# A change to a kernel

A Trainium2 kernel in raw Bass. Each change is traced through the code before it is run; then its result is given, and at the end why.

## The inputs

From the reference program:

~~~python
D_MODEL = 1024
BATCH = 1
SEQ = 256
DEPTH = 2
D_CONV = D_MODEL
CONV_GROUPS = 8
SHORT_CONV_K = 3
D_RNN = D_MODEL
RNN_HEADS = 4
RNN_HEAD_DIM = D_RNN // RNN_HEADS
RNN_CONV_K = 4
LRU_C = 8.0
N_BRANCH = 2
D_FF = 2816
D_IN = 3 * D_CONV + 2 * D_RNN + N_BRANCH * D_MODEL
SPLITS = (D_CONV, 2 * D_CONV, 3 * D_CONV, 3 * D_CONV + D_RNN, 3 * D_CONV + 2 * D_RNN)
ALPHA = (2.0 * DEPTH) ** 0.25
BETA = (8.0 * DEPTH) ** -0.25
LN_EPS = 1e-5
CTX_LEN = 256
GRID_W = 64
NORM_EPS = 1e-6
HY_WIDTH = 1024
HY_SHORT = 3
HY_EMB = 33
HY_BANDS = (HY_EMB - 1) // 2
HY_HIDDEN = 64
HY_TARGET = 1e-2
HY_SHORT_DECAY_PCT = 0.3
HY_LONG_DECAY_PCT = 1.5
ATT_HEADS = 8
ATT_KV_HEADS = 2
HEAD_DIM = 128
ATT_WIDTH = ATT_HEADS * HEAD_DIM
Q_BLOCK = 128
ROPE_THETA = 10000.0
EVEN_MIX = HY_WIDTH + ATT_WIDTH
EVEN_SPLITS = (3 * HY_WIDTH, HY_WIDTH, ATT_WIDTH, ATT_KV_HEADS * HEAD_DIM, ATT_KV_HEADS * HEAD_DIM, ATT_WIDTH)
EVEN_IN = sum(EVEN_SPLITS)
ML_HEADS = 8
ML_QK = 128
ML_V = 256
def setup_inputs(seed=0):
    out = dict(first_inputs(seed))
    for name, value in second_inputs(seed + 1).items():
        if name != "x":
            out[name + "_2"] = value
    return out
def setup_inputs(seed=0):
    import zlib
    import numpy as np
    out = dict(_drawn_inputs(seed))
    spreads = {}
    factors = {'b_merge': 4.488,
     'rc_b': 3.362,
     'rg_b': 8.0,
     'g_pre_2': 3.146,
     'g_post_2': 3.855,
     'e_conv_b_2': 5.447,
     'e_filt_freq_2': 8.0,
     'e_q_norm_2': 8.0,
     'e_k_norm_2': 8.0,
     'o_conv_b_2': 60.568,
     'o_head_norm_2': 23.979}
    for name, (base, spread) in spreads.items():
        noise = np.random.default_rng([zlib.crc32(name.encode()), seed]).standard_normal(out[name].shape)
        drawn = base * np.exp(spread * noise) if base else spread * noise
        out[name] = jnp.asarray(drawn.astype(out[name].dtype))
    for name, factor in factors.items():
        out[name] = (out[name] * factor).astype(out[name].dtype)
    return out
~~~

## The kernel

This version passes the check below. Parts that the changes do not touch are left out, as marked.

~~~python
from contextlib import ExitStack
import concourse.bass as bass
import numpy as np
from concourse import mybir
F32 = mybir.dt.float32
I32 = mybir.dt.int32
F32R = mybir.dt.float32r
ACT = mybir.ActivationFunctionType
ALU = mybir.AluOpType
P = 128
D = 1024
KT = D // P
SEQ = 256
# ... lines 14 to 33 left out
LCOL = {}
# ... lines 35 to 39 left out
LCOLS = _at
# ... lines 41 to 44 left out
ROWS = 2 * SEQ
GRID_W = 64
# ... lines 47 to 51 left out
ML_HEADS, ML_V = 8, 256
# ... lines 53 to 87 left out
def number_blocks():
    block, half, n, h = {}, {}, 0, 0
# ... lines 90 to 108 left out
    slot, before, after, last = {}, {}, {}, {}
# ... lines 110 to 152 left out
        if place in MOD_GROUPS:
# ... lines 154 to 232 left out
def build(nc, weights, mods, cols, lnrows, consts, cols2, hy_consts, filt, gate_w, ctx_rows, x, out):
    plan = plan_banks()
    n_blocks = weights.shape[0]
    with ExitStack() as ctx:
# ... lines 237 to 242 left out
        def place(name, shape, dt=F32, offset=None):
            if offset is None:
                offset = at[0]
                at[0] += -(-4 * int(np.prod(shape[1:])) // 32) * 32
            return nc.alloc_sbuf_tensor_at(name, shape, dt, offset=offset)
# ... lines 248 to 280 left out
        arena_at = at[0]
        arena = place("arena", [P, (SBUF_END - arena_at) // 32 * 8])
        x2_hi = place("x2_hi", [P, KT, ROWS], F32R, xt_at)
        xt = place("xt", [P, KT, ROWS], F32, arena_at)
        x2_lo = place("x2_lo", [P, KT, ROWS], F32R, arena_at)
        gt_hi = place("gt_hi", [P, FT, SEQ], F32R, arena_at)
        gt_lo = place("gt_lo", [P, FT, SEQ], F32R, arena_at + 4 * FT * SEQ)
        top = [0]
        def part(n, *dims):
            view = arena[:, top[0]:top[0] + n]
            top[0] += n
            if len(dims) == 2:
                view = view.rearrange("p (a b) -> p a b", a=dims[0])
            return view
        top[0] = 2 * FT * SEQ
        warm = arena[:, 0:512]
        sg = part(1024, 2, 512)
        top[0] = 0
        c_sb = part(512, 2, SEQ)
        ctmp = part(1024, 4, SEQ)
        ut_at, ut = arena_at + 4 * top[0], part(2048, KT, SEQ)
        xct_at, xct = arena_at + 4 * top[0], part(2048, KT, SEQ)
        th_i_at, th_i = arena_at + 4 * top[0], part(2048, KT, SEQ)
        th_r_at, th_r = arena_at + 4 * top[0], part(2048, KT, SEQ)
        a_t_at, a_t = arena_at + 4 * top[0], part(2048, KT, SEQ)
        gy_at, gy = arena_at + 4 * top[0], part(2048, KT, SEQ)
        th_g_at, th_g = arena_at + 4 * top[0], part(4096, 2 * KT, SEQ)
        ut_hi = place("ut_hi", [P, KT, SEQ], F32R, arena_at + 4 * top[0])
# ... lines 309 to 314 left out
        mt_hi = place("mt_hi", [P, KT, SEQ], F32R, th_r_at)
        mt_lo = place("mt_lo", [P, KT, SEQ], F32R, xct_at)
        second = KT * ROWS
        top[0] = second
        mixt_at, mixt = arena_at + 4 * top[0], part(2 * KT * ROWS, 2 * KT, ROWS)
        heads_at = top[0]
# ... lines 321 to 323 left out
        tail = top[0]
        prod = part(8 * P).rearrange("p (c k w n) -> p c k w n", c=2, k=2, w=2)
        unfolded = part(2 * SEQ, 2, SEQ)
        top[0] = heads_at
        window = part(2 * D, 2, D)
        f_abs = window
        filt_sb = place("filt_sb", [P, FILTCOLS], F32, arena_at + 4 * top[0])
        f_mag = part(2 * D, 2, D)
        top[0] = FT * SEQ * 2
        sin_out, sin_in = ([part(SEQ) for _ in range(2)] for _ in range(2))
        mod_at = (SBUF_END - arena_at) // 32 * 8 - 512
        mod_rows = arena[0:98, mod_at:mod_at + 2 * P].rearrange("p (m n) -> p m n", m=2)
        mod_w = [arena[:, at_:at_ + BLK].rearrange("p (k n) -> p k n", k=KT)
                 for at_ in (2 * FT * SEQ + 1024, 2 * FT * SEQ + 1024 + BLK)]
# ... lines 338 to 342 left out
        mixt_hi = place("mixt_hi", [P, 2 * KT, ROWS], F32R, xt_at)
        mixt_lo = place("mixt_lo", [P, 2 * KT, ROWS], F32R, mixt_at)
        top[0] = second + KT * ROWS
        pad = part(3 * 2 * (SEQ + 2)).rearrange("p (c w n) -> p c w n", c=3, w=2)
        conved = part(3 * ROWS, 3, ROWS)
        hy_g = part(ROWS)
        assert top[0] <= heads_at
        hy_gt = place("hy_gt", [P, 4, P], F32, cv_at)
        z512 = z[:].rearrange("p r (h n) -> p (r h) n", h=2)
        top[0] = heads_at
        k_t = part(KV_HEADS * ROWS, KV_HEADS, ROWS)
        v_sb = part(4 * 256, 4, 256)
        q_sb = part(2 * ROWS, 2, ROWS)
        p_sb = part(2 * ROWS, 2, ROWS)
        q_sq = z512[:, 3, :]
        pt_sb = part(6 * SEQ, 6, SEQ)
        th_a = part(2 * ROWS, 2, ROWS)
# ... lines 360 to 365 left out
        twice = [slice(HY_HIDDEN * j, HY_HIDDEN * (j + 1)) for j in range(2)]
        hy_w3 = [filt_sb[rows_, SEQ + 2 * HY_HIDDEN:FILTCOLS - 4] for rows_ in twice]
        hyf = filt_sb[:, FILTCOLS - 4:FILTCOLS]
        top[0] = second
        mt2_at, mt2 = arena_at + 4 * top[0], part(2 * KT * SEQ, 2 * KT, SEQ)
        mt2_lo = place("mt2_lo", [P, 2 * KT, SEQ], F32R, mt2_at)
        g_at = arena_at + 4 * top[0]
        g_i, g_b, g_c, g_m, g_t, g_u = (part(ROWS) for _ in range(6))
        hi_parts = ((6, g_at), (4, bcast_at + 4 * D), (4, cv_at), (2, z_at + 4 * 3 * 512))
# ... lines 375 to 387 left out
        assert top[0] >= heads_at
        dec_at, dec = arena_at + 4 * top[0], part(2 * 4 * SEQ).rearrange("p (d k t) -> p d k t", d=2, k=4)
        gw = place("gw", [P, KT, P], F32, dec_at)
        gw_lo = place("gw_lo", [P, KT, P], F32R, dec_at)
        gw_hi = place("gw_hi", [P, KT, P], F32R, dec_at + 4 * KT * P)
# ... lines 393 to 400 stand in the diff
        z_ml = part(2 * SEQ, 2, SEQ)
        den = part(32)
        banks = ctx.enter_context(nc.psum_tensor("banks", [P, 8, 512], F32))
        yacc = banks[:, 4:8, :].rearrange("p (r h) n -> p r (h n)", r=RT)
        wt_in = [sem(f"wt_in{s}") for s in range(RING)]
        full = [sem(f"full{b}") for b in range(8)]
        free = [sem(f"free{b}") for b in range(8)]
# ... lines 408 to 424 left out
        m_done = sem("m_done")
        names = ("ctx_in", "hy_in", "gw_in", "cond_done", "unfolded", "mod_a", "mod_b", "var_done", "dev_done", "ssq_done", "gain_done", "gcol_done",
                 "sin_in", "sin_out", "f_done", "abs_in", "abs_out", "conv_done", "copied", "th_done", "hg_in",
                 "prod_done", "mix_done", "sq_done", "root2", "kn_done", "k_done", "qg_done", "rope_done", "row_ok",
# ... lines 429 to 435 stand in the diff
        out_done = sem("out_done")
        block = ctx.enter_context(nc.Block())
        def uses_before(i, key):
            if key[0] == "layer":
                bank, n, _ = plan["layer", i][key[1:]]
                return bank, n
            bank, n, per = plan[key[0]][key[1:]]
# ... lines 443 to 458 left out
        def norm_col(name, l, n, k):
            at_ = l * LCOLS + LCOL[name] + 8 * n + k
            return colsb[:, at_:at_ + 1]
# ... lines 462 to 490 left out
        def second_used(eng, h):
# ... lines 492 to 504 left out
            elif kind == "qkv":
                filled(eng, rest[0], "ml", *(("k",), ("v", 1))[side])
            else:
                filled(eng, rest[0], "ml", "oz"[side])
# ... lines 509 to 531 left out
        def _(sp):
# ... lines 533 to 546 left out
            for r in range(RT):
                for half in range(2):
                    cols_ = slice(half * 512, (half + 1) * 512)
                    sp.wait_ge(S2["out_ready"], 2 * r + half + 1)
                    sp.dma_start(out[:, r * P:(r + 1) * P, cols_].rearrange("o p d -> p (o d)"), xrow[:, r, cols_])\
# ... lines 552 to 554 left out
        def _(pool):
# ... lines 556 to 571 left out
            def load_rows(l, n):
                if 3 * l + n:
                    pool.wait_ge(S2["rows_ok"], 3 * l + n)
# ... lines 575 to 609 left out
        def _(pe):
# ... lines 611 to 744 left out
            def rows(l, n, src_hi, src_lo, kind, *key, halves, depth, ready, between=None):
                def products(h, r, u, low):
                    _, hi, lo = half_views(h)
                    half, k = (u0[h] + u) // depth, (u0[h] + u) % depth
# ... lines 749 to 753 left out
                    if low and k == depth - 1:
                        mm.then_inc(full[4 + 2 * r + half], 1)
# ... lines 756 to 785 left out
            def filters(q):
# ... lines 787 to 798 left out
                elif q in (4, 5):
                    t = q - 4
                    pe.wait_ge(S2["sin_out"], 2)
                    for c in range(4):
                        b = use("f3", t, c)
                        group(banks[:, b, :], [(sin_out[1][twice[c % 2], t * P:(t + 1) * P],
                                                hy_w3[c % 2][:, c * 512:(c + 1) * 512])],
                              done=b)
# ... lines 807 to 825 left out
            def group(out, pairs, done=None):
                for n, (lhs, rhs) in enumerate(pairs):
                    mm = nc.tensor.matmul(out, lhs, rhs, start=n == 0, stop=n == len(pairs) - 1)
                if done is not None:
                    mm.then_inc(full[done], 1)
                return mm
# ... lines 832 to 875 left out
            def tile_t(out, h, t, cols_n=ROWS, c0=0, ready=None):
                _, hi, lo = half_views(h)
                part_, cols_ = slice(t * P, (t + 1) * P), slice(c0, c0 + cols_n)
# ... lines 879 to 908 left out
            def turn_all(src):
                for r in range(4):
                    pe.wait_ge(S2[("row_act", "row_dve")[r % 2]], r // 2 + 1)
# ... lines 912 to 917 left out
            def turn_segment(w):
                for r in range(2):
                    pe.wait_ge(S2[("row_act", "row_dve")[r]], 2 + w + 1)
# ... lines 921 to 1037 left out
            def out_half(seg, kind, j, side, s_hi, s_lo, tiles, key, ready):
# ... lines 1039 to 1043 left out
                def products(r, u, low):
                    k = k0 + u
                    rows_ = slice(r * P, (r + 1) * P)
                    out_ = banks[:, plan[seg]["y", *key(h, r)][0], :]
# ... lines 1048 to 1052 left out
                if last:
# ... lines 1054 to 1056 left out
                    for r in range(tiles):
# ... lines 1058 to 1060 left out
                        mm.then_inc(full[plan[seg]["y", *key(h, r)][0]], 1)
# ... lines 1062 to 1074 left out
            def even_half(j, side):
                out_half("even_y", "ey", j, side, lambda k, rows_: mixt_hi[:, k, rows_],
                         lambda k, rows_: mixt_lo[:, k, rows_], 4, lambda h, r: (h, r),
                         lambda k: pe.wait_ge(S2["mix_split"], k + 1))
# ... lines 1079 to 1083 left out
            for t in range(2):
                pe.wait_ge(S2["sq_done"], t + 1)
                b = take(pe, 0, "kv", "kss", t)
                group(banks[:, b, :], [(ones, th_a[:, t, :])], done=b)
# ... lines 1088 to 1090 left out
            for t in range(2):
                pe.wait_ge(S2["kn_done"], t + 1)
                b = take(pe, 0, "kv", "kr", t)
                group(banks[:, b, 0:SEQ], [(perm, k_t[:, t, 0:SEQ])], done=b)
# ... lines 1095 to 1123 left out
            pe.wait_ge(S2["gw_split"], 1)
            def gate_columns(b, w):
                cols_ = slice(w * SEQ, (w + 1) * SEQ)
                out = banks[:, b, cols_]
                for k in range(KT):
                    if k % 2 == 0:
                        pe.wait_ge(S2["x2_hi"], KT + 4 * w + k // 2 + 1)
                    nc.tensor.matmul(out, gw_hi[:, k, :], x2_hi[:, k, cols_], start=k == 0, stop=False)
                    nc.tensor.matmul(out, gw_lo[:, k, :], x2_hi[:, k, cols_], start=False, stop=False)
                for k in range(KT):
                    if k % 2 == 0:
                        pe.wait_ge(S2["x2_split"], KT + 4 * w + k // 2 + 1)
                    mm = nc.tensor.matmul(out, gw_hi[:, k, :], x2_lo[:, k, cols_], start=False, stop=k == KT - 1)
                return mm
            def queries(i):
                b = take(pe, i, "ml", "q")
                tile_t(banks[:, b, 0:SEQ], HALF_OF[DEPTH, "qkv", i, 0], 0, SEQ).then_inc(full[b], 1)
            def keys(i):
                b = take(pe, i, "ml", "k")
                tile_t(banks[:, b, :], HALF_OF[DEPTH, "qkv", i, 0], 1).then_inc(full[b], 1)
            def value_tile(i, r):
                b = take(pe, i, "ml", "v", r // 2) if r % 2 == 0 else plan["ml"]["v", r // 2][0]
# ... lines 1146 to 1148 left out
            def output_gates(i):
                b = take(pe, i, "ml", "o")
                for r in range(RT):
                    mm = tile_r(banks[:, b, r * ML_V:(r + 1) * ML_V], HALF_OF[DEPTH, "oz", i, 0], r)
                mm.then_inc(full[b], 1)
                b = take(pe, i, "ml", "z")
# ... lines 1155 to 1160 left out
            keys_bank, first_keys = take(pe, 0, "ml", "k"), HALF_OF[DEPTH, "qkv", 0, 0]
# ... lines 1162 to 1165 left out
            tile_t(banks[:, keys_bank, SEQ:ROWS], first_keys, 1, SEQ, SEQ).then_inc(full[keys_bank], 1)
# ... lines 1167 to 1190 left out
            def odd_half(j, side):
                out_half("odd_y", "oy", j, side, lambda k, rows_: mt2_hi[k // 2][:, k % 2, rows_],
                         lambda k, rows_: mt2_lo[:, k, rows_], RT, lambda h, r: (r, h),
                         lambda k: pe.wait_ge(S2["mt_split"], k // 2 + 1))
            for i in range(ML_HEADS):
                if i:
                    output_gates(i)
                for d in range(2):
                    take(pe, i, "ml", "mb", d)
                for d, c0 in ((0, SEQ), (1, 0)):
                    b = plan["ml"]["mb", d][0]
                    sel = ident[32 * d:32 * d + 32, 32 * d + i:32 * d + i + 1].to_broadcast([32, P])
                    group(banks[:, b, d * SEQ:(d + 1) * SEQ], [(sel, g_m[32 * d:32 * d + 32, c0:c0 + SEQ])], done=b)
                pe.wait_ge(S2["qk_done"], i + 1)
                for half in range(2):
                    b = take(pe, i, "ml", "s", half)
                    for j in range(2):
                        kt = 2 * (1 - half) + j
                        mm = group(banks[:, b, j * SEQ:(j + 1) * SEQ], [(k_ml[:, kt * P:(kt + 1) * P], q_ml[:])])
                    mm.then_inc(full[b], 1)
                if i + 1 < ML_HEADS:
# ... lines 1212 to 1214 left out
                    pe.wait_ge(S2["gcol_done"], 2)
                    for h in range(2):
                        gain_rows(take(pe, 0, "tail", "gg", h), 1, 0, h)
                    odd_half(0, 0)
# ... lines 1219 to 1231 stand in the diff
                else:
                    odd_half(0, 1)
                    odd_half(1, 0)
                pe.wait_ge(S2["hn_done"], 2 * i + 2)
                b = take(pe, i, "ml", "t")
# ... lines 1237 to 1244 left out
        def _(act):
# ... lines 1246 to 1298 left out
            def copy(dst, src, then=None, func=ACT.Copy, **kw):
                x = nc.scalar.activation(dst, src, func, **kw)
                if then is not None:
                    x.then_inc(then, 1)
# ... lines 1303 to 1410 left out
            def dev_copy(dst, var, n):
                act.wait_ge(S2["root_in"], n)
# ... lines 1413 to 1436 left out
            act.wait_ge(S2["root_x"], 1)
# ... lines 1438 to 1458 left out
            for i in range(KT):
# ... lines 1460 to 1477 left out
                copy(unfolded[:, 0, :], banks[:, b, SEQ:ROWS])
# ... lines 1479 to 1506 left out
            def weights_exp(h, rows_):
                for r in rows_:
                    act.wait_ge(S2["p_done"], 4 * h + r + 1)
                    b = plan["heads"]["s", r][0]
                    n = ROWS if r < RT else SEQ
# ... lines 1512 to 1558 left out
            for j in range(3):
                for side in range(0 if j else 1, 2):
                    after(DEPTH, "ey", j, side)
                if j == 1:
                    act.wait_ge(S2["gw_in"], 16)
                    copy(gw_hi[:], gw[:], S2["gw_hi"])
# ... lines 1565 to 1576 left out
            act.wait_ge(S2["root_x"], 2)
            copy(yrow[:, 0, :], xrow[:, 0, :], S2["row_act"], scale=rs[:, 6:7])
            act.wait_ge(S2["gain_done"], 2)
            def segment(w):
                cols_ = slice(w * SEQ, (w + 1) * SEQ)
                for q in range(4):
                    if q % 2 == 0:
                        b = filled(act, 0, "odd", "pre", w, q)
                        for k in (2 * q, 2 * q + 1):
                            x = A.activation(xt[:, k, cols_], banks[:, b, (k % 2) * SEQ:(k % 2 + 1) * SEQ], ACT.Identity,
# ... lines 1587 to 1591 left out
                    copy(x2_hi[:, 2 * q:2 * q + 2, cols_], xt[:, 2 * q:2 * q + 2, cols_], S2["x2_hi"])
# ... lines 1593 to 1596 left out
            act.wait_ge(S2["root_x"], 3)
            copy(yrow[:, 2, :], xrow[:, 2, :], S2["row_act"], scale=rs[:, 30:31])
# ... lines 1599 to 1607 left out
            def ml_in(i):
                b = filled(act, i, "ml", "q")
                act.wait_ge(S2["qk_conv"], i + 1)
                copy(q_pad[:, 1:1 + SEQ], banks[:, b, 0:SEQ], free[b])
                b = filled(act, i, "ml", "k")
                copy(k_pad[:, :, 1:1 + SEQ], banks[:, b, :].rearrange("p (w n) -> p w n", w=2), free[b])
                if i == 0:
                    b = filled(act, 0, "odd", "gq")
                    copy(g_b[0:32, 0:SEQ], banks[0:32, b, SEQ:ROWS])
                    copy(g_b[0:32, SEQ:ROWS], banks[0:32, b, 0:SEQ])
                    copy(g_b[32:64, :], banks[32:64, b, :])
                    A.drain().then_inc(S2["gate_rows"], 1)
                    act.sem_inc(free[b], 1)
                    ml_silu(0)
# ... lines 1622 to 1628 stand in the diff
                copy(z512[:, 0, 0:SEQ], q_ml[:], None, ACT.Tanh, scale=0.5)
                copy(z512[:, 1, :], k_ml[:], S2["qk_th"], ACT.Tanh, scale=0.5)
            def ml_gates(i):
                b = filled(act, i, "ml", "o")
                copy(o_ml[:].rearrange("p a b -> p (a b)"), banks[:, b, :], free[b], ACT.Tanh, scale=0.5)
                if i < ML_HEADS - 1:
                    after(DEPTH, "oz", i, 0)
                if i == 0:
                    act.wait_ge(S2["gate_ab"], 2)
                    copy(g_u[0:64, 0:SEQ], g_u[0:64, SEQ:ROWS], S2["em_in"], ACT.Exp, scale=-1.0)
                b = filled(act, i, "ml", "z")
                copy(z_ml[:].rearrange("p a b -> p (a b)"), banks[:, b, :], S2["ml_th"], ACT.Tanh, scale=0.5)
            def mix_rounded(i):
                act.wait_ge(S2["t_done"], 2 * i + 2)
                copy(mt2_hi[i], mt2[:, 2 * i:2 * i + 2, :], S2["mt_hi"])
            for i in range(ML_HEADS):
# ... lines 1645 to 1654 left out
                if i == ML_HEADS - 1:
                    after(DEPTH, "oz", i, 0)
                mb_banks = [filled(act, i, "ml", "mb", d) for d in range(2)]
# ... lines 1658 to 1660 left out
                for d in range(2):
                    b = mb_banks[d]
                    mb = banks[:, b, d * SEQ:(d + 1) * SEQ]
                    for kt in range(2):
                        copy(dec[:, d, kt, :], mb, None, ACT.Exp, scale=-1.0, bias=ml_c[:, MLC + 4 * d + kt:MLC + 4 * d + kt + 1])
                    kt, r = (0, 1) if d == 0 else (1, 0)
                    copy(dec[:, d, 2 + kt, r * P:(r + 1) * P], banks[:, b, d * SEQ + r * P:d * SEQ + (r + 1) * P], None,
                         ACT.Exp, scale=-1.0, bias=ml_c[:, MLC + 4 * d + 2 + kt:MLC + 4 * d + 3 + kt])
                for d in range(2):
                    for r in range(2):
# ... lines 1671 to 1676 stand in the diff
                for d in range(2):
                    for r in range(RT):
                        b = filled(act, i, "ml", "n", d, r)
                        copy(den[:, 2 * d + r:2 * d + r + 1], banks[:, b, ML_V:ML_V + 1], S2["den_in"])
                act.wait_ge(S2["ml_ss_in"], i + 1)
                for r in range(RT):
                    copy(p_ml[:, 0, 0, :], h_ml[:, r, :], S2["ml_ss"], ACT.Square, accum_out=den[:, 16 + r:17 + r])
                    A.drain()
            for j in range(3):
                for side in range(2):
                    after(DEPTH, "oy", j, side)
                if j == 0:
                    mix_rounded(ML_HEADS - 1)
# ... lines 1690 to 1696 left out
        def _(dve):
            v = nc.vector
            def features_lo(l, n, split):
                for b in range(4):
                    dve.wait_ge(x_hi_done, 8 * split + 2 * b + 2)
                    x = banks[:, b, :]
                    if l is not None:
                        x = z512[:, b, :]
                        for k in (2 * b, 2 * b + 1):
                            half = slice((k % 2) * SEQ, (k % 2 + 1) * SEQ)
                            v.tensor_scalar(x[:, half], banks[:, b, half], norm_col("ln_g", l, n, k),
                                            norm_col("ln_b", l, n, k), ALU.mult, ALU.add)
                        v.drain()
                    v.tensor_tensor(x_lo[:, 2 * b:2 * b + 2, :].rearrange("p k n -> p (k n)"), x,
                                    x_hi[:, 2 * b:2 * b + 2, :].rearrange("p k n -> p (k n)").bitcast(F32),
                                    ALU.subtract).then_inc(free[b], 1)
            def flat(t):
                return t.rearrange("p a b -> p (a b)")
            def mod_add(group):
                b = filled(dve, *mod_key("mcol", group))
                for i, m in enumerate(MOD_SETS[group]):
# ... lines 1718 to 1732 left out
            def sine_angle(n, key):
# ... lines 1734 to 1740 left out
                v.tensor_scalar(w_, w_, MAGIC, None, ALU.subtract)
                for part_ in TWO_PI_PARTS:
                    v.drain()
                    v.scalar_tensor_tensor(u, w_, -part_, u, ALU.mult, ALU.add)
                v.drain()
                v.tensor_scalar(u, u, PI_BELOW, -PI_BELOW, ALU.min, ALU.max).then_inc(S2["sin_in"], 1)
            def filters(q):
# ... lines 1748 to 1751 left out
                elif q in (4, 5):
                    t = q - 4
                    for c in range(4):
                        b = filled(dve, DEPTH - 1, "layer", "f3", t, c)
                        cols_ = slice((c % 2) * 512, (c % 2 + 1) * 512)
                        dst = (f_sum, window)[c // 2]
                        v.tensor_tensor(dst[:, t, cols_], window[:, t, cols_], banks[:, b, :], ALU.mult)\
                            .then_inc(free[b], 1)
                elif q == 6:
# ... lines 1761 to 1763 left out
                    v.tensor_tensor(flat(f_dif[:]), flat(f_sum[:]), flat(window[:]), ALU.subtract)
# ... lines 1765 to 1775 left out
            def weights_lo(h):
                dve.wait_ge(w_hi_done, h + 1)
                raw, hi, lo = half_views(h)
                v.tensor_tensor(lo, raw, hi.bitcast(F32), ALU.subtract).then_inc(w_lo_done, 1)
# ... lines 1780 to 1795 left out
            def row_sum(l, n, r, half, alpha):
                cols_ = slice(half * 512, (half + 1) * 512)
                b = filled(dve, l, "layer", "y", n, r, half)
                v.scalar_tensor_tensor(z[:, r, cols_], xrow[:, r, cols_], alpha, banks[:, b, :], ALU.mult, ALU.add)\
                    .then_inc(free[b], 1)
                v.drain()
                v.bn_stats(stats[:, r, half, :], z[:, r, cols_])
# ... lines 1803 to 1805 left out
            def norm(l, n, alpha, eps):
                for r in range(RT):
# ... lines 1808 to 1816 left out
                    if (l, n) != (DEPTH - 1, 2):
# ... lines 1818 to 1824 left out
                        if r == 0:
                            v.tensor_scalar(xrow[:, r, :], z[:, r, :], mv[:, r, 0:1], y, ALU.subtract, ALU.mult)                                .then_inc(norm_done, 1)
                        else:
                            for half in range(2):
                                cols_ = slice(half * 512, (half + 1) * 512)
                                v.tensor_scalar(xrow[:, r, cols_], z[:, r, cols_], mv[:, r, 0:1], y, ALU.subtract,
# ... lines 1831 to 1834 left out
                    halves = [slice(half * 512, (half + 1) * 512) for half in range(2)]
                    def centred(c0, n_cols):
                        cols_ = slice(c0, c0 + n_cols)
                        v.scalar_tensor_tensor(xrow[:, r, cols_], z[:, r, cols_], mv[:, r, 0:1], bcast[:, 0, cols_],
                                               ALU.subtract, ALU.mult)
# ... lines 1840 to 1856 left out
            def row_gained(l, n, r, step):
# ... lines 1858 to 1862 left out
                if r + step == 2:
                    x.then_inc(S2["rows_ok"], 1)
                    v.drain()
            def ffn(l, f):
                for j in range(FJ):
# ... lines 1868 to 1879 left out
                    v.tensor_tensor(lo, s, hi.bitcast(F32), ALU.subtract).then_inc(free[b], 1)
# ... lines 1881 to 1939 left out
            for l in range(DEPTH):
# ... lines 1941 to 1948 left out
                for h in range(HEADS):
                    two = slice(2 * h, 2 * h + 2)
# ... lines 1951 to 1977 left out
                    split(xc_hi[:, two, :], xc_lo[:, two, :], xct[:, two, :]).then_inc(xc_done, 1)
# ... lines 1979 to 1985 left out
                    split(ut_hi[:, two, :], ut_lo[:, two, :], ut[:, two, :]).then_inc(S2["ut_done"], 1)
# ... lines 1987 to 1989 left out
                for h in range(HEADS):
# ... lines 1991 to 1994 left out
                    two = slice(2 * h, 2 * h + 2)
# ... lines 1996 to 2034 left out
                for q in range(2):
                    for side in range(2):
                        b = filled(dve, l, "layer", "or", q, side)
                        k = 4 * q + 2 * side
                        two = slice(k, k + 2)
# ... lines 2040 to 2045 left out
                        split(mt_hi[:, two, :], mt_lo[:, two, :], mt[:, two, :]).then_inc(m_done, 1)
# ... lines 2047 to 2060 left out
            def root_of(y, v_, d, u, n):
                v.tensor_scalar(u, v_, -0.5, None, ALU.mult)
                v.drain().then_inc(S2["root_in"], 1)
                dve.wait_ge(S2["root_out"], n)
# ... lines 2065 to 2091 left out
            v.drain().then_inc(S2["root_x"], 1)
            for r in (1, 3):
                v.tensor_scalar(erow[:, r, :], xrow[:, r, :], rs[:, 28 + r:29 + r], None, ALU.mult)\
                    .then_inc(S2["row_dve"], 1)
# ... lines 2096 to 2202 left out
            def weights_max(h, rows_):
                for r in rows_:
                    b = filled(dve, h, "heads", "s", r)
                    n = ROWS if r < RT else SEQ
# ... lines 2207 to 2211 left out
            def weights_scale(h, rows_):
                for r in rows_:
                    n = ROWS if r < RT else SEQ
# ... lines 2215 to 2229 left out
            def mix_split(*tiles):
                for k in tiles:
                    dve.wait_ge(S2["mix_hi"], k + 1)
                    v.tensor_tensor(mixt_lo[:, k, :], mixt[:, k, :], mixt_hi[:, k, :].bitcast(F32), ALU.subtract)\
                        .then_inc(S2["mix_split"], 1)
# ... lines 2235 to 2240 left out
            for t in range(2):
                dve.wait_ge(S2["root2"], t + 1)
                b = plan["kv"]["kss", t][0]
# ... lines 2244 to 2273 left out
            mix_split(0, 1, 2, 3)
            weights_max(h, (2, 3))
            weights_scale(h, (2, 3))
            mix_split(4, 5, 6, 7)
            after(DEPTH, "qg", h // 2, 1)
            mix_split(*range(KT, 2 * KT - 1))
            after(DEPTH, "ey", 0, 0)
            head_out(h)
            mix_split(2 * KT - 1)
            def gained(seg, h, tiles, key, layer):
                for r in range(tiles):
                    b = plan[seg]["y", *key(h, r)][0]
# ... lines 2286 to 2288 left out
            def post(seg, tiles, key, layer):
                for p in range(tiles // 2):
                    for r in (2 * p, 2 * p + 1):
                        b = plan[seg]["y", *key(1, r)][0]
# ... lines 2293 to 2298 left out
                    for r in (2 * p, 2 * p + 1):
                        for h in range(2):
                            dve.sem_inc(free[plan[seg]["y", *key(h, r)][0]], 1)
                    v.tensor_scalar(mean, mean, 1.0 / D, 4 * NORM_EPS, ALU.mult, ALU.add)
                    if p:
# ... lines 2304 to 2307 left out
                        v.drain().then_inc(S2["root_x"], 1)
                        v.tensor_scalar(yrow[:, 1, :], xrow[:, 1, :], rs[:, 7:8], None, ALU.mult)\
                            .then_inc(S2["row_dve"], 1)
# ... lines 2311 to 2317 left out
            for j in range(3):
                for side in range(0 if j else 1, 2):
                    after(DEPTH, "ey", j, side)
                if j == 1:
                    dve.wait_ge(S2["gw_hi"], 1)
                    v.tensor_tensor(gw_lo[:], gw[:], gw_hi[:].bitcast(F32), ALU.subtract).then_inc(S2["gw_split"], 1)
# ... lines 2324 to 2326 left out
            def segment(w):
                cols_ = slice(w * SEQ, (w + 1) * SEQ)
                for q in (1, 3):
                    b = filled(dve, 0, "odd", "pre", w, q)
                    for k in (2 * q, 2 * q + 1):
                        x = v.tensor_scalar(xt[:, k, cols_], banks[:, b, (k % 2) * SEQ:(k % 2 + 1) * SEQ],
                                            gain[:, 1, k, w:w + 1], mod[:, 1, k, w:w + 1], ALU.mult, ALU.add)
                    x.then_inc(free[b], 1)
                for q in range(4):
                    dve.wait_ge(S2["x2_hi"], KT + 4 * w + q + 1)
                    ks = slice(2 * q, 2 * q + 2)
                    v.tensor_tensor(x2_lo[:, ks, cols_], xt[:, ks, cols_], x2_hi[:, ks, cols_].bitcast(F32),
                                    ALU.subtract).then_inc(S2["x2_split"], 1)
# ... lines 2340 to 2346 left out
            G = slice(0, 64)
# ... lines 2348 to 2350 left out
            v.tensor_scalar(rs[:, 26:28], rs[:, 2:4], 1.0 / D, NORM_EPS, ALU.mult, ALU.add)
            v.drain()
            root(rs[:, 30:32], rs[:, 26:28], rs[:, 14:16], rs[:, 10:12])
            v.drain().then_inc(S2["root_x"], 1)
# ... lines 2355 to 2361 stand in the diff
            below = g_u[:, 0:64].rearrange("p (r d h) -> p r d h", r=4, d=2)
            v.tensor_scalar(below, raw, 0.0, None, ALU.min)
            v.tensor_scalar(ratio, raw, 0.0, None, ALU.max).then_inc(free[b], 1)
            v.drain()
            v.tensor_tensor(neg, below, ratio, ALU.subtract)
# ... lines 2367 to 2385 left out
            v.tensor_tensor(g_pad[:, :, :, 0:ML_HEADS], below, series, ALU.subtract)
            v.drain().then_inc(S2["gate_log"], 1)
            weights_lo(HALF_OF[DEPTH, "oz", 0, 0])
            def qk_conv(i):
                v.tensor_copy(ml_c[:, 0:MLC], c2[:, i * MLC + C2["ml"]:(i + 1) * MLC + C2["ml"]])
# ... lines 2391 to 2393 left out
                released(dve, i, "ml", "q")
                released(dve, i, "ml", "k")
# ... lines 2396 to 2412 left out
            for p0, p1, to, at_c, n in ((0, 32, 0, SEQ, SEQ), (0, 32, SEQ, 0, SEQ), (32, 64, 0, 0, ROWS)):
                v.tensor_tensor(g_c[p0:p1, to:to + n], g_all[p0:p1, at_c:at_c + n], g_b[p0:p1, to:to + n], ALU.subtract)
# ... lines 2415 to 2420 left out
            for p0, p1, c0 in ((0, 32, SEQ), (32, 64, 0)):
                v.tensor_tensor(g_u[p0:p1, SEQ:ROWS], g_b[p0:p1, c0:c0 + SEQ], g_m[p0:p1, c0:c0 + SEQ], ALU.add)
# ... lines 2423 to 2426 left out
            def head_gates(i):
                mc = ml_c[:, MLC:MLC + 8].rearrange("p (d k) -> p d k", d=2)
                v.tensor_copy(mc[:, 0, :], c4[:, 0, :, i:i + 1].squeeze(2))
                v.tensor_copy(mc[:, 1, 0:2], c4[:, 1, 2:4, i:i + 1].squeeze(2))
# ... lines 2431 to 2436 stand in the diff
                v.tensor_tensor(mt2_lo[:, tiles, :], mt2[:, tiles, :], mt2_hi[i].bitcast(F32), ALU.subtract)\
                    .then_inc(S2["mt_split"], 1)
            for i in range(ML_HEADS):
                if i:
# ... lines 2441 to 2444 left out
                v.drain().then_inc(S2["qk_done"], 1)
                if i < ML_HEADS - 1:
                    after(DEPTH, "qkv", i, 1)
                if i == 0:
# ... lines 2449 to 2454 stand in the diff
                v.scalar_tensor_tensor(flat(z_ml[:]), flat(z_ml[:]), 1.0, banks[:, b, :], ALU.add, ALU.mult)\
                    .then_inc(free[b], 1)
                for d in range(2):
                    b = filled(dve, i, "ml", "mb", d)
# ... lines 2459 to 2462 left out
                if i == ML_HEADS - 1:
                    after(DEPTH, "qkv", i, 1)
                bs = [filled(dve, i, "ml", "s", half) for half in range(2)]
                for d in range(2):
                    dve.wait_ge(S2["dec_done"], i * 2 + d + 1)
                    for half in range(2):
                        x = v.scalar_tensor_tensor(p_ml[:, d, 2 * half:2 * half + 2, :].rearrange("p k t -> p (k t)"),
# ... lines 2470 to 2479 stand in the diff
                    mt_split(i - 1)
                dve.wait_ge(S2["den_in"], i * 4 + 4)
                v.scalar_tensor_tensor(den[:, 4:8], den[:, 0:4], -1.0, den[:, 0:4], ALU.mult, ALU.max)
                v.drain()
# ... lines 2484 to 2487 left out
                for r in range(RT):
                    b = plan["ml"]["n", 0, r][0]
                    v.tensor_scalar(h_ml[:, r, :], banks[:, b, 0:ML_V], den[:, 8 + r:9 + r], None, ALU.mult)\
                        .then_inc(free[b], 1)
                v.drain()
                for r in range(RT):
                    b = plan["ml"]["n", 1, r][0]
                    v.scalar_tensor_tensor(h_ml[:, r, :], banks[:, b, 0:ML_V], den[:, 10 + r:11 + r], h_ml[:, r, :],
# ... lines 2496 to 2500 left out
                v.tensor_scalar(den[:, 20:22], den[:, 16:18], 1.0 / ML_V, 4 * NORM_EPS, ALU.mult, ALU.add)
                v.drain()
                rsqrt(den[:, 22:24], den[:, 20:22], den[:, 24:26])
                for r in range(RT):
                    v.tensor_scalar(h_ml[:, r, :], h_ml[:, r, :], den[:, 22 + r:23 + r], None, ALU.mult)\
                        .then_inc(S2["hn_done"], 1)
# ... lines 2507 to 2512 stand in the diff
                for t in range(2):
                    v.scalar_tensor_tensor(flat(mt2)[:, i * 2 * SEQ + t * SEQ:i * 2 * SEQ + (t + 1) * SEQ],
                                           banks[:, b, t * SEQ:(t + 1) * SEQ], ml_c[:, 8 + t:9 + t], z_ml[:, t, :],
# ... lines 2516 to 2521 stand in the diff
                for side in range(2):
                    after(DEPTH, "oy", j, side)
                if j == 1:
                    gained("odd_y", 0, RT, lambda h, r: (r, h), 1)
            for r in range(RT):
# ... lines 2527 to 2531 left out
                v.tensor_tensor(yrow[:, r, 512:1024], banks[:, plan["odd_y"]["y", r, 1][0], :], bcast[:, 0, 512:1024],
# ... lines 2533 to 2542 left out
                for half in range(2):
                    cols_ = slice(half * 512, (half + 1) * 512)
                    v.scalar_tensor_tensor(xrow[:, r, cols_], yrow[:, r, cols_], y, xrow[:, r, cols_], ALU.mult,
                                           ALU.add).then_inc(S2["out_ready"], 1)
# ... lines 2547 to 2584 left out
def second_blocks(i):
# ... lines 2586 to 2603 left out
    for h in range(ML_HEADS):
# ... lines 2605 to 2609 left out
def second_columns(i):
# ... lines 2611 to 2620 left out
    ml = []
    for h in range(ML_HEADS):
        for base in (0, D):
            s = slice(base + P * h, base + P * (h + 1))
            ml += [i["o_conv_w_2"][0][j, s] for j in range(3)] + [i["o_conv_b_2"][0][s]]
        ml += [i["o_head_norm_2"][0][256 * h + P * t:256 * h + P * (t + 1)] for t in range(2)]
    parts.append(np.stack(ml, 1))
    gb = np.zeros((P, 1), np.float32)
    for g in range(4):
        p0 = 32 * (g // 2) + 64 * (g % 2)
        gb[p0:p0 + ML_HEADS, 0] = i["o_gate_b_2"][0][ML_HEADS * g:ML_HEADS * (g + 1)]
    parts.append(gb)
    return np.concatenate(parts, 1)
def gate_weights(i):
    w = np.zeros((D, 2, 64), np.float32)
    for g in range(4):
        c0 = 32 * (g // 2)
        w[:, g % 2, c0:c0 + ML_HEADS] = i["o_w_in_2"][0][:, 8 * D + ML_HEADS * g:8 * D + ML_HEADS * (g + 1)]
    return np.ascontiguousarray(w.reshape(KT, P, 2, 64).transpose(1, 0, 2, 3).reshape(P, -1))
def filter_weights(i):
# ... lines 2641 to 2650 left out
    for j, name in enumerate(("e_filt_b1_2", "e_filt_b2_2", "e_filt_freq_2")):
        out[:, FILTCOLS - 4 + j] = i[name][0]
    return out
def resident_constants():
# ... lines 2655 to 2665 left out
    rows_, cols_ = (pos // GRID_W).astype(f32), (pos % GRID_W).astype(f32)
    ang = np.concatenate([np.tile(inv[:, None] * p_[None, :], (2, 1)) for p_ in (rows_, cols_)], 0).astype(f32)
# ... lines 2668 to 2708 left out
~~~

## The check

Each version is built for the chip and then run in the instruction-level simulator with its race detector on. The run must end, and the outputs must be finite and agree with the reference within bounds. A version can fail by a data race, a semaphore race, a deadlock, NaN or inf, wrong values, a read of memory that it has not written, or a refusal by the build. The simulator fills memory that was never written with NaN and refuses most reads of bytes that still belong to an earlier tile. The race detector takes semaphore waits and drains, with what follows from them, as order. Queue order serves between TensorE's matmuls and transposes, except in the row-tile case below; on another engine it does not order a compute instruction's write after an earlier compute instruction's read, whatever the distance. It also counts as data races, when nothing orders them, two engines on one PSUM bank and 32-partition quadrant, reads included; two matmuls from different row tiles of one tiling mode into one bank and quadrant; and two Pool instructions in which different Q7 cores both read or both write the same 16 partitions, the cores being counted from each operand's start partition. A wait on an engine's compute instruction covers its earlier compute instructions. Most reads of SBUF or PSUM bytes last written under another tensor's name are refused, padding included.

## Change 1, to the kernel above

~~~diff
--- before.py
+++ after.py
@@ -393,8 +393,12 @@
         yrow = arena[:, top[0]:top[0] + 4 * D].rearrange("p (r n) -> p r n", r=4)
         q_ml = part(SEQ)
         k_ml = part(ROWS)
-        v_ml = part(4 * (ML_V + 1), 4, ML_V + 1)
+        v_hi = place("v_hi", [P, 4, ML_V + 2], F32R, arena_at + 4 * top[0])
+        part(4 * (ML_V + 2))
+        v_lo = place("v_lo", [P, 4, ML_V], F32R, g_at + 4 * 4 * ROWS)
+        p_hi = place("p_hi", [P, 2, 4, SEQ], F32R, dec_at)
         dmask = part(2 * SEQ, 2, SEQ)
+        p_lo = place("p_lo", [P, 2, 4, SEQ], F32R, arena_at + 4 * top[0])
         p_ml = part(2 * 4 * SEQ).rearrange("p (d k t) -> p d k t", d=2, k=4)
         o_ml = part(RT * ML_V, RT, ML_V)
         h_ml = part(RT * ML_V, RT, ML_V)
@@ -429,7 +433,7 @@
                  "p_done", "pn_done", "post_ss", "post_done", "gates_done", "rows_done", "qk_conv", "qk_th",
                  "qk_done", "dm_done", "dec_done", "pml_done", "den_in", "ml_th", "ml_ss_in", "ml_ss", "hn_done",
                  "ut_done", "gate_exp", "gate_ab", "gate_in", "gate_log", "gate_rows", "dec_zero", "ct_in", "em_in", "t_done", "even_free", "x2_hi", "x2_split", "mix_hi",
-                 "mix_split", "root_x", "row_act", "row_dve", "gw_hi", "gw_split", "mt_hi", "mt_split", "out_ready", "rows_ok", "root_in", "root_out")
+                 "mix_split", "root_x", "row_act", "row_dve", "gw_hi", "gw_split", "mt_hi", "mt_split", "out_ready", "rows_ok", "root_in", "root_out", "p_raw", "p_hi", "v_hi")
         S2 = {name: sem(name) for name in names}
         sp_exp = sem("sp_exp")
         sp_abs = sem("sp_abs")
@@ -1219,13 +1223,20 @@
                 released(pe, i, "ml", "v", 0)
                 released(pe, i, "ml", "v", 1)
                 for d in range(2):
-                    pe.wait_ge(S2["pml_done"], 4 * i + 2 * d + 2)
+                    pe.wait_ge(S2["pml_done"], 6 * i + 3 * d + 3)
                     for r in range(RT):
                         b = take(pe, i, "ml", "n", d, r)
                         own = [2 + j for j in range(2) if (j <= r if d == 0 else j >= r)]
-                        group(banks[:, b, 0:ML_V + 1],
-                              [(p_ml[:, d, kt, r * P:(r + 1) * P], v_ml[:, (kt + 2) % 4, :]) for kt in [0, 1] + own],
-                              done=b)
+                        cols_ = slice(r * P, (r + 1) * P)
+                        for kt in [0, 1] + own:
+                            at_ = (kt + 2) % 4
+                            nc.tensor.matmul(banks[:, b, 0:ML_V + 2], p_hi[:, d, kt, cols_], v_hi[:, at_, :],
+                                             start=kt == 0, stop=False)
+                            nc.tensor.matmul(banks[:, b, 0:ML_V], p_hi[:, d, kt, cols_], v_lo[:, at_, :],
+                                             start=False, stop=False)
+                            mm = nc.tensor.matmul(banks[:, b, 0:ML_V + 2], p_lo[:, d, kt, cols_], v_hi[:, at_, :],
+                                                  start=False, stop=kt == own[-1])
+                        mm.then_inc(full[b], 1)
                 if i + 1 < ML_HEADS:
                     for r in range(4):
                         value_tile(i + 1, r)
@@ -1622,7 +1633,7 @@
                 after(DEPTH, "qkv", i, 0)
                 for t in range(2):
                     b = filled(act, i, "ml", "v", t)
-                    copy(v_ml[:, 2 * t:2 * t + 2, 0:ML_V], banks[:, b, :].rearrange("p (w n) -> p w n", w=2), free[b])
+                    copy(v_hi[:, 2 * t:2 * t + 2, 0:ML_V], banks[:, b, :].rearrange("p (w n) -> p w n", w=2), S2["v_hi"])
                 after(DEPTH, "qkv", i, 1)
             def ml_silu(i):
                 act.wait_ge(S2["copied"], i + 1)
@@ -1671,6 +1682,13 @@
                         x = A.activation(dec[:, d, 2 + r, r * P:(r + 1) * P], dmask[:, d, r * P:(r + 1) * P], ACT.Exp,
                                          scale=-1.0, bias=ml_c[:, MLC + 4 * d + 2 + r:MLC + 4 * d + 3 + r])
                     A.drain().then_inc(S2["dec_done"], 1)
+                for d in range(2):
+                    act.wait_ge(S2["p_raw"], 4 * i + 2 * d + 1)
+                    copy(p_hi[:, d, 0:2, :], p_ml[:, d, 0:2, :], S2["p_hi"])
+                    act.wait_ge(S2["p_raw"], 4 * i + 2 * d + 2)
+                    copy(p_hi[:, d, 2 + d, :], p_ml[:, d, 2 + d, :], S2["p_hi"])
+                    one = slice((1 - d) * P, (2 - d) * P)
+                    copy(p_hi[:, d, 3 - d, one], p_ml[:, d, 3 - d, one], S2["p_hi"])
                 after(DEPTH, "oz", i, 1)
                 if i:
                     mix_rounded(i - 1)
@@ -2355,7 +2373,9 @@
             v.tensor_scalar(yrow[:, 3, :], xrow[:, 3, :], rs[:, 31:32], None, ALU.mult).then_inc(S2["row_dve"], 1)
             after(DEPTH, "ey", 3, 1)
             segment(1)
-            v.memset(v_ml[:, :, ML_V:ML_V + 1], 1.0)
+            v.memset(v_hi[:, :, ML_V:ML_V + 2].bitcast(F32), 1.0)
+            v.drain()
+            v.tensor_copy(v_hi[:, :, ML_V:ML_V + 2], v_hi[:, :, ML_V:ML_V + 2].bitcast(F32))
             b = filled(dve, 0, "odd", "gr")
             raw = banks[:, b, :].rearrange("p (r g d h) -> p r g d h", r=4, g=2, d=2)[:, :, 1, :, 0:ML_HEADS]
             neg, y, ratio, square, series = g_row
@@ -2431,6 +2451,11 @@
                 v.tensor_copy(mc[:, 1, 2:4], c4[:, 1, 0:2, i:i + 1].squeeze(2))
                 v.tensor_copy(ml_c[:, MLC + 8:MLC + 12].rearrange("p (d r) -> p d r", d=2),
                               e4[:, :, :, i:i + 1].squeeze(3))
+            def values_lo(i, t):
+                dve.wait_ge(S2["v_hi"], 2 * i + t + 1)
+                b = plan["ml"]["v", t][0]
+                v.tensor_tensor(v_lo[:, 2 * t:2 * t + 2, :], banks[:, b, :].rearrange("p (w n) -> p w n", w=2),
+                                v_hi[:, 2 * t:2 * t + 2, 0:ML_V].bitcast(F32), ALU.subtract).then_inc(free[b], 1)
             def mt_split(i):
                 dve.wait_ge(S2["mt_hi"], i + 1)
                 tiles = slice(2 * i, 2 * i + 2)
@@ -2449,6 +2474,8 @@
                     released(dve, 0, "odd", "ct")
                     released(dve, 0, "odd", "em")
                     head_gates(0)
+                    values_lo(0, 0)
+                    values_lo(0, 1)
                     v.drain()
                 dve.wait_ge(S2["ml_th"], i + 1)
                 b = plan["ml"]["z",][0]
@@ -2470,10 +2497,16 @@
                                                    banks[:, bs[half], :], 0.25 * HD ** -0.5,
                                                    dec[:, d, 2 * half:2 * half + 2, :].rearrange("p k t -> p (k t)"),
                                                    ALU.mult, ALU.mult)
-                        x.then_inc(S2["pml_done"], 1)
+                        x.then_inc(S2["p_raw"], 1)
                 v.drain()
                 for bb in (plan["ml"]["mb", 0][0], plan["ml"]["mb", 1][0], *bs):
                     dve.sem_inc(free[bb], 1)
+                for d in range(2):
+                    one = slice((1 - d) * P, (2 - d) * P)
+                    for part_, at_ in enumerate(((slice(0, 2), slice(0, SEQ)), (2 + d, slice(0, SEQ)), (3 - d, one))):
+                        dve.wait_ge(S2["p_hi"], 6 * i + 3 * d + part_ + 1)
+                        v.tensor_tensor(p_lo[:, d, at_[0], at_[1]], p_ml[:, d, at_[0], at_[1]], p_hi[:, d, at_[0], at_[1]].bitcast(F32),
+                                        ALU.subtract).then_inc(S2["pml_done"], 1)
                 for side in range(2):
                     after(DEPTH, "oz", i, side)
                 if i:
@@ -2507,6 +2540,7 @@
                 v.drain()
                 if i + 1 < ML_HEADS:
                     after(DEPTH, "qkv", i + 1, 0)
+                    values_lo(i + 1, 0)
                 else:
                     after(DEPTH, "oy", 0, 0)
                 b = filled(dve, i, "ml", "t")
@@ -2516,6 +2550,8 @@
                                            ALU.mult, ALU.mult).then_inc(S2["t_done"], 1)
                 v.drain()
                 dve.sem_inc(free[b], 1)
+                if i + 1 < ML_HEADS:
+                    values_lo(i + 1, 1)
             after(DEPTH, "oy", 0, 1)
             mt_split(ML_HEADS - 1)
             for j in (1, 2):
~~~

### Trace

1. Hunks in order.
- Layout: `v_ml` becomes `v_hi` [P,4,258] F32R; `v_lo` sits at `g_at + 4*4*ROWS`; `p_hi` at `dec_at`; `p_lo` at the address of `p_ml`.
- Semaphores: `p_raw`, `p_hi` and `v_hi` are added.
- PE: waits `pml_done >= 6i+3d+3`; three float32r matmuls per `kt` into the "n" banks.
- ACT `ml_in`: copies the v bank to `v_hi`, increments `v_hi` and no longer `free[b]`.
- ACT head loop: six copies `p_ml -> p_hi`, gated by `p_raw`.
- DVE: memset and in-place copy of `v_hi[:, :, 256:258]`.
- DVE: `values_lo` writes `v_lo` and increments `free[b]`; called for head 0.
- DVE: products increment `p_raw`; six subtractions into `p_lo` increment `pml_done`.
- DVE: `values_lo(i+1, 0)` and `values_lo(i+1, 1)` late in trip i.

2. Addresses. `dec` is the arena view `part(2*4*SEQ)`, 2048 floats at `dec_at`. `p_hi` is 2·4·256 = 2048 elements at `dec_at`, so `p_hi[:, d, k, t]` covers the bytes of `dec[:, d, k, t]` under a new name. `p_lo` is placed at `top[0]` just before `part` hands out `p_ml`, so it overlays `p_ml`. `g_at + 4*4*ROWS` skips four parts (`g_i, g_b, g_c, g_m`), so `v_lo` (1024 floats) covers `g_t` and `g_u`. Growth is 1032 − 1028 = 4 floats, too small to need a sum.

3. Semaphore counts. DVE increments `p_raw` four times per head, in order (d, half). ACT waits 4i+2d+1 and 4i+2d+2: 1, 2, 3, 4 for i=0; 13 to 16 for i=3; 29 to 32 for i=7. ACT increments `p_hi` six times per head and DVE waits 6i+3d+part+1: 1 to 6, up to 43 to 48. PE waits 3 and 6, and 45 and 48 on the last head. `v_hi` gets two per head, waited at 2i+t+1. `free[b]` of the v banks still gets one increment per fill, now from DVE. Each new semaphore has a single incrementing engine, and the counts agree.

4. Do ACT's writes to `p_hi` race with DVE's reads of `dec`? The copy into `p_hi[:, d, 0:2, :]` waits `p_raw >= 4i+2d+1`, raised by the product that read `dec[:, d, 0:2, :]`. The copies into `2+d` and `3-d` follow the wait for 4i+2d+2, raised by the product that read `dec[:, d, 2:4, :]`. Both waits sit on the reading instruction, which orders them.

5. Which parts of `dec` are rewritten under the arena name in each trip? ACT writes:
- `dec[:, d, 0, :]` and `dec[:, d, 1, :]` in full.
- d=0: `(kt, r) = (0, 1)` gives `dec[:, 0, 2, 128:256]`. d=1: `(1, 0)` gives `dec[:, 1, 3, 0:128]`.
- Diagonals `dec[:, d, 2+r, rP:(r+1)P]`: `[d, 2, 0:128]` and `[d, 3, 128:256]`.

Not written in the loop are `dec[:, 0, 3, 0:128]` and `dec[:, 1, 2, 128:256]`. The name `dec_zero` suggests a one-time zeroing; those lines are left out.

6. Which parts does `p_hi` overwrite? d=0: `[0, 0:2, :]`, `[0, 2, :]`, and `one = 128:256` gives `[0, 3, 128:256]`. d=1: `[1, 0:2, :]`, `[1, 3, :]`, and `one = 0:128` gives `[1, 2, 0:128]`. This set equals the rewritten set of step 5. The two masked blocks keep their arena-name contents, so DVE's full read of `dec[:, d, 2:4, :]` in trip i+1 meets no `p_hi` bytes.

7. Does PE read only written `p_hi` and `p_lo`? d=0, r=0: `own=[2]`, reads `[0, 2, 0:128]`; r=1: `own=[2,3]`, columns 128:256. d=1, r=0: `own=[2,3]`, columns 0:128; r=1: `own=[3]`. All lie inside the set of step 6, and DVE writes `p_lo` over the same slices. The skipped blocks are never operands.

8. `p_lo` over `p_ml`. The in-place subtraction waits `p_hi`, so ACT has read that slice. The `v.drain()` after the products orders DVE's own read. The next products rewrite `p_ml` in full after DVE's wait on `den_in >= 4i+4`, which follows ACT's `filled(... "n", d, r)` and so PE's last matmul. ACT's next `dec` writes follow the same `filled` waits for PE's reads. DVE's reads of `p_hi` are covered by `ml_ss_in`, waited by ACT each trip.

9. An added instruction's neighbour on ACT: `copy(p_ml[:, 0, 0, :], h_ml[:, r, :], ..., ACT.Square)` uses `p_ml[0,0]` as scratch. It now lands on `p_lo` bytes, after all four `filled("n")` waits, when PE is done with them. ACT's earlier read of that slice is covered through `p_hi`, `pml_done` and `full`. DVE rewrites the slice before its next read, after a wait on `ml_ss` whose line is left out.

10. `v_hi` and `v_lo` across heads. `value_tile(i+1, r)` follows the "n" matmuls on PE, so `full` of the v bank covers PE's reads of `v_hi` and `v_lo`. `values_lo` waits `v_hi`, which also separates ACT's and DVE's reads of the bank. `released(pe, i, "ml", "v", t)` waits on `free[b]`, now raised by the `v_lo` write itself, so PE reads finished tiles.

11. `v_lo` over `g_t` and `g_u` at head 0. The calls follow `released(dve, 0, "odd", "ct")` and `released(dve, 0, "odd", "em")`. The "em" release implies PE consumed the `em_in` result, so ACT's Exp on `g_u` and PE's read are complete. `head_gates` reads `c4` and `e4`, whose definitions are left out, with no drain before `values_lo(0, 0)`. If they were views of `g_t` or `g_u`, a same-engine write after read would race at i=0 and later heads would read `v_lo` bytes. The printed lines do not show that. `g_m`, read every head by PE, ends just below `v_lo`.

12. Can moving `free` to DVE close a cycle? In trip i, `values_lo(i+1, 0)` needs PE's value tiles, issued before `pe.wait_ge(hn_done, 2i+2)`, and DVE raises `hn_done` earlier anyway. `values_lo(i+1, 1)` comes after DVE's use of bank "t". A cycle would need the "t" bank to wait on the v1 bank's `free`; `plan_banks` is left out. For head 0, ACT's `v_hi` copies come in `ml_in`, ahead of its loop work, and the printed waits there do not depend on DVE's later position.

13. Operands and accumulation. Output 258 columns fits one bank, with even widths 258 and 256. Only `kt == 0` has `start`; it sets the bits on columns 0:258 before the 0:256 matmul adds. The Trainium skill, PSUM — Partial Sum Buffer, states a later matmul adds where bits are set. Column 256 gets (p_hi + p_lo)·1, the denominator. The ones are memset, drained, then rewritten as F32R under `v_hi`'s name; later `free` increments from DVE cover them for PE. `values_lo` has one PSUM input, as allowed. The dropped lo·lo term is second order.

14. Weighing. No printed line yields a certain fault. The riskiest new access is `p_hi` over `dec`, closed by the `one` slice that spares the masked blocks and by the `p_raw` waits. The residual risks are the `v_lo` overlay of step 11, the bank plan of step 12 and the build's float32r checks. The version is expected to pass.

Verdict before the run: it passes the check (chance of passing: 66 in 100).

### Result

The version passed the check.

## Why change 1 passed

A near version read memory that it had not written, or went out of bounds:

~~~text
RuntimeError: Attempt to read data for sbuf tensor arena_74 (id: 32) accessed memory that's potentially conflicting with
  - p_hi_104 (line 247, 
~~~

From that version to this one:

~~~diff
--- before.py
+++ after.py
@@ -1224,5 +1224,5 @@
                 released(pe, i, "ml", "v", 1)
                 for d in range(2):
-                    pe.wait_ge(S2["pml_done"], 4 * i + 2 * d + 2)
+                    pe.wait_ge(S2["pml_done"], 6 * i + 3 * d + 3)
                     for r in range(RT):
                         b = take(pe, i, "ml", "n", d, r)
@@ -1684,8 +1684,10 @@
                     A.drain().then_inc(S2["dec_done"], 1)
                 for d in range(2):
-                    for half in range(2):
-                        act.wait_ge(S2["p_raw"], 4 * i + 2 * d + half + 1)
-                        two = slice(2 * half, 2 * half + 2)
-                        copy(p_hi[:, d, two, :], p_ml[:, d, two, :], S2["p_hi"])
+                    act.wait_ge(S2["p_raw"], 4 * i + 2 * d + 1)
+                    copy(p_hi[:, d, 0:2, :], p_ml[:, d, 0:2, :], S2["p_hi"])
+                    act.wait_ge(S2["p_raw"], 4 * i + 2 * d + 2)
+                    copy(p_hi[:, d, 2 + d, :], p_ml[:, d, 2 + d, :], S2["p_hi"])
+                    one = slice((1 - d) * P, (2 - d) * P)
+                    copy(p_hi[:, d, 3 - d, one], p_ml[:, d, 3 - d, one], S2["p_hi"])
                 after(DEPTH, "oz", i, 1)
                 if i:
@@ -2501,8 +2503,8 @@
                     dve.sem_inc(free[bb], 1)
                 for d in range(2):
-                    for half in range(2):
-                        dve.wait_ge(S2["p_hi"], 4 * i + 2 * d + half + 1)
-                        two = slice(2 * half, 2 * half + 2)
-                        v.tensor_tensor(p_lo[:, d, two, :], p_ml[:, d, two, :], p_hi[:, d, two, :].bitcast(F32),
+                    one = slice((1 - d) * P, (2 - d) * P)
+                    for part_, at_ in enumerate(((slice(0, 2), slice(0, SEQ)), (2 + d, slice(0, SEQ)), (3 - d, one))):
+                        dve.wait_ge(S2["p_hi"], 6 * i + 3 * d + part_ + 1)
+                        v.tensor_tensor(p_lo[:, d, at_[0], at_[1]], p_ml[:, d, at_[0], at_[1]], p_hi[:, d, at_[0], at_[1]].bitcast(F32),
                                         ALU.subtract).then_inc(S2["pml_done"], 1)
                 for side in range(2):
~~~

`p_hi` is placed at `dec_at` with the same 2048-element shape, so each copy into it renames bytes of `dec`, an `arena` view. The check refuses most reads of bytes last written under another tensor's name; that rule decides the case.

Each head, ScalarE rewrites `dec[:, d, 0:2, :]`, the diagonals and one off-diagonal block per `d`. It never rewrites `dec[:, 0, 3, 0:128]` or `dec[:, 1, 2, 128:256]` in the printed loop, yet VectorE reads `dec[:, d, 2 * half:2 * half + 2, :]` whole.

The line `one = slice((1 - d) * P, (2 - d) * P)` limits the copy into `p_hi[:, d, 3 - d, one]` to the rewritten half, so both blocks stay under `arena`. TensorE's `own` list never reads them.

The near version copied `p_hi[:, d, two, :]` over full rows, covering both blocks. Its message, a read of `arena_74` conflicting with `p_hi_104`, names no instruction as far as it is printed; the reader is likely VectorE's product in head 1. In the kernel before the change, no printed line of the loop writes those blocks under another tensor's name. Those blocks would likely have received zeros (the zeroing lines are left out), so harm on the chip is unclear; not run. With three slices per `d`, ScalarE's copies raise `p_hi` six times per head and VectorE's subtractions raise `pml_done` six times, hence TensorE's wait for `6 * i + 3 * d + 3`.

The trace in hindsight. The forecast was right. Steps 5 and 6 decided it: the set `p_hi` overwrites equals the set rewritten as `dec`. The pass settles, for the checker only, the `v_lo` overlay on `g_t` and `g_u` (step 11), the bank cycle (step 12) and the build's float32r checks (step 13). Left-out lines carried the `dec_zero` zeroing (step 5), the wait on `ml_ss` (step 9), the meaning of the "em" release (step 11) and the call position of `ml_in`, whose body is printed (steps 10, 12).

To carry over. When a new tensor is placed over a buffer that a loop rewrites only in part, list the slices rewritten each trip under the old name. Check that the new tensor's writes stay inside that set wherever the old name is later read whole.
